# A change to a kernel

A Trainium2 kernel in raw Bass. Each change is traced through the code before it is run; then its result is given, and at the end why.

## The inputs

From the reference program:

~~~python
D_MODEL = 1024
BATCH = 1
SEQ = 512
DEPTH = 1
ATTN_WIDTH = D_MODEL // 2
ATTN_HEAD_DIM = 64
ATTN_QK_DIM = ATTN_HEAD_DIM // 2
ATTN_HEADS = ATTN_WIDTH // ATTN_HEAD_DIM
POOL_WIDTH = D_MODEL // 4
POOL_WINDOWS = (2, 4, 8, 16)
POOL_GROUPS = len(POOL_WINDOWS)
POOL_GROUP_DIM = POOL_WIDTH // POOL_GROUPS
CONV_WIDTH = D_MODEL // 4
CONV_GROUPS = 4
CONV_K = 3
MIX_WIDTH = ATTN_WIDTH + POOL_WIDTH + CONV_WIDTH
IN_WIDTH = 3 * ATTN_WIDTH + POOL_WIDTH + 3 * CONV_WIDTH
D_FF = ((8 * D_MODEL // 3 + 255) // 256) * 256
Q_BLOCK = 128
EPS = 1e-6
N_MEM = 256
BLOCK = 128
FOX_HEADS = 8
FOX_HD = 64
SWA_HEADS = 8
SWA_KV_HEADS = 2
SWA_HD = 64
WINDOW = 128
MEM_HEADS = 4
MEM_HD = 128
N_BRANCH = 3
PEER_HEADS = 8
N_KEYS = 128
N_EXPERTS = N_KEYS * N_KEYS
PEER_QD = 256
PEER_TOPK = 16
PEER_CHUNK = 128
NEG_INF = -1e30
FOX_W = FOX_HEADS * FOX_HD
SWA_W = SWA_HEADS * SWA_HD
SWA_KV_W = SWA_KV_HEADS * SWA_HD
MEM_W = MEM_HEADS * MEM_HD
_drawn_inputs = setup_inputs
def setup_inputs(seed=0):
    out = dict(first_inputs(seed))
    for name, value in second_inputs(seed + 1).items():
        if name != "x":
            out[name + "_2"] = value
    return out
def setup_inputs(seed=0):
    import zlib
    import numpy as np
    out = dict(_drawn_inputs(seed))
    spreads = {}
    factors = {'lambda_q1': 8.0,
     'lambda_k1': 8.0,
     'lambda_q2': 5.238,
     'lambda_k2': 8.0,
     'norm1_g_2': 5.862,
     'b_gate_2': 8.0,
     'fox_q_g_2': 8.0,
     'fox_k_g_2': 8.0,
     'swa_q_g_2': 8.0,
     'swa_k_g_2': 8.0,
     'swa_sinks_2': 37.2,
     'mem_norm_g_2': 8.0,
     'mem_q_g_2': 8.0,
     'mem_k_g_2': 8.0,
     'norm2_g_2': 40.035}
    for name, (base, spread) in spreads.items():
        noise = np.random.default_rng([zlib.crc32(name.encode()), seed]).standard_normal(out[name].shape)
        drawn = base * np.exp(spread * noise) if base else spread * noise
        out[name] = jnp.asarray(drawn.astype(out[name].dtype))
    for name, factor in factors.items():
        out[name] = (out[name] * factor).astype(out[name].dtype)
    return out
~~~

## The kernel

This version passes the check below. Parts that the changes do not touch are left out, as marked.

~~~python
from contextlib import ExitStack
import concourse.bass as bass
from concourse import mybir
P = 128
T = 512
QT = T // P
D = 1024
KD = D // P
DFF = 2816
FT = DFF // P
FFN_GROUPS = (8, 8, 6)
HEADS = 8
HD = 64
# ... lines 14 to 23 left out
SLAB = 2048
# ... lines 25 to 27 left out
ADA_FIRST = 8
# ... lines 29 to 64 left out
TABLES = [("ident", 128), ("mean_all", 128), ("mean_64", 128), ("mean_128", 128), ("distance", 896),
# ... lines 66 to 77 left out
    def take(self, sem, k=1):
        self.count[sem.name] = self.count.get(sem.name, 0) + k
        self.eng.wait_ge(sem, self.count[sem.name])
def build(nc, x_in, stream, cols_in, tables_in, mem_in, keys_in, u_rows, v_rows, out):
    g_dram = nc.dram_tensor("gates_dram", [GB, P, KEYS, GT], F32, kind="Internal").ap()
    gelu_dram = nc.dram_tensor("gelu_dram", [PAIRS, P, 2, TD], F32, kind="Internal").ap()
    with ExitStack() as ctx:
        def sb(name, shape, dt=F32):
            return ctx.enter_context(nc.sbuf_tensor(name, shape, dt))
        def sem(name):
            return ctx.enter_context(nc.semaphore(name))
# ... lines 89 to 101 left out
        raw = sb("raw", [P, 2, SLAB])
# ... lines 103 to 113 left out
        small = sb("small", [P, 88])
# ... lines 115 to 117 left out
        roots = small[:, 56:88]
        two_banks = [ctx.enter_context(nc.psum_tensor(f"banks{2 * i}", [P, 1024], F32)) for i in range(4)]
        bank = [two_banks[i // 2][:, 512 * (i % 2):512 * (i % 2) + 512] for i in range(8)]
# ... lines 121 to 130 left out
        ident, mean_all, mean_64, mean_128 = (tab[:, i * P:(i + 1) * P] for i in range(4))
# ... lines 132 to 134 left out
        S = [at(512 * i, 512) for i in range(8)]
# ... lines 136 to 193 left out
        slab_loaded = [sem("slab_loaded0"), sem("slab_loaded1")]
        ada_loaded = [sem(f"ada_loaded{i}") for i in range(ADA_FIRST)]
        ada_used = sem("ada_used")
        ada_times_c = sem("ada_times_c")
        zero_ready = sem("zero_ready")
        slab_half, v_half = sem("slab_half"), sem("v_half")
        slab_split = sem("slab_split")
        slab_used = sem("slab_used")
        const_loaded, table_loaded = sem("const_loaded"), sem("table_loaded")
        lin_ready = [sem(f"lin_ready{i}") for i in range(4)]
        lin_free = [sem(f"lin_free{i}") for i in range(4)]
        work_ready = [sem(f"work_ready{i}") for i in range(2)]
        work_free = [sem(f"work_free{i}") for i in range(2)]
        turn_ready = [sem(f"turn_ready{i}") for i in range(2)]
        turn_free = [sem(f"turn_free{i}") for i in range(2)]
        act_stage, dve_stage = sem("act_stage"), sem("dve_stage")
        act_step, dve_step = sem("act_step"), sem("dve_step")
        lo_ready = sem("lo_ready")
        gate_ready = sem("gate_ready")
        c_loaded, c_ready = sem("c_loaded"), sem("c_ready")
        square_ready = sem("square_ready")
# ... lines 215 to 220 stand in the diff
        whole_ready = sem("whole_ready")
        hi_ready = sem("hi_ready")
        exp_ready = sem("exp_ready")
        p_ready = sem("p_ready")
        values_used = sem("values_used")
        diff_ready = sem("diff_ready")
        small_ready, small_done = sem("small_ready"), sem("small_done")
        hot_ready, hot_used = sem("hot_ready"), sem("hot_used")
        g_copied, g_stored = sem("g_copied"), [sem("g_stored0"), sem("g_stored1")]
        pair_loaded = [sem("pair_loaded0"), sem("pair_loaded1")]
        gelu_stored = [sem("gelu_stored0"), sem("gelu_stored1")]
        a_ready, gelu_ready, act_ready = sem("a_ready"), sem("gelu_ready"), sem("act_ready")
        act_hi_ready, act_lo_ready = sem("act_hi_ready"), sem("act_lo_ready")
        x_done, stored = sem("x_done"), sem("stored")
        index_ready = sem("index_ready")
        u_gathered, v_gathered = [sem(f"u_gathered{i}") for i in range(U_GOT)], [sem(f"v_gathered{i}") for i in range(V_GOT)]
        u_dotted, v_added = sem("u_dotted"), sem("v_added")
        rows_ready = sem("rows_ready")
# ... lines 239 to 242 left out
        NORMS = {
# ... lines 244 to 247 left out
            "mem": (mem_t, MEM, lambda k: c_("g_mem", k), None, "B"),
            "peer": (X, T, lambda k: c_("g_norm2", k), None, "A"),
        }
        HEAD_NORMS = {
            "subln": ([Ot[:, i, :] for i in range(4)], T, mean_64, lambda i: small[:, 8 + i:9 + i]),
            "fox_q": ([Qt[:, i, :] for i in range(4)], T, mean_64, lambda i: small[:, 16:17]),
            "fox_k": ([Kt[:, i, :] for i in range(4)], T, mean_64, lambda i: c_("g_fox_k")),
            "swa_q": ([Qt[:, i, :] for i in range(4)], T, mean_64, lambda i: small[:, 17:18]),
            "swa_k": ([Kt[:, 0, :]], T, mean_64, lambda i: c_("g_swa_k")),
            "mem_q": ([Qt[:, i, :] for i in range(4)], T, mean_128, lambda i: small[:, 18:19]),
            "mem_k": ([mem_kt[:, i, :] for i in range(4)], MEM, mean_128, lambda i: c_("g_mem_k")),
        }
        def att(kind):
            if kind == "diff":
                return dict(heads=HEADS, parts=2, k0=lambda q: 0, k1=lambda q: QT,
                            q=lambda h, p: (Qt[64 * (h % 2) + 32 * p:64 * (h % 2) + 32 * p + 32, h // 2, :]),
                            k=lambda h, p: (Kt[64 * (h % 2) + 32 * p:64 * (h % 2) + 32 * p + 32, h // 2, :]),
                            v=lambda h, j: V[:, j, HD * h:HD * h + HD], m=HD,
                            o=lambda h: (64 * (h % 2), h // 2, Ot))
            if kind == "fox":
                return dict(heads=HEADS, parts=1, k0=lambda q: 0, k1=lambda q: q + 1,
                            q=lambda h, p: Qt[64 * (h % 2):64 * (h % 2) + 64, h // 2, :],
                            k=lambda h, p: Kt[64 * (h % 2):64 * (h % 2) + 64, h // 2, :],
                            v=lambda h, j: V[:, j, HD * h:HD * h + HD], m=HD,
                            o=lambda h: (64 * (h % 2), h // 2, Ot))
            if kind == "swa":
                return dict(heads=HEADS, parts=1, k0=lambda q: max(q - 1, 0), k1=lambda q: q + 1,
                            q=lambda h, p: Qt[64 * (h // 4):64 * (h // 4) + 64, h % 4, :],
                            k=lambda h, p: Kt[64 * (h // 4):64 * (h // 4) + 64, 0, :],
                            v=lambda h, j: V[:, j, HD * (h // 4):HD * (h // 4) + HD], m=HD,
# ... lines 278 to 282 left out
            return [(h, q) for h in range(a["heads"]) for q in range(QT)]
        BRANCHES = ("fox", "swa", "mem")
        def p_place(kind, u, p, turn0):
            return S[2 + u % 2] if kind == "diff" and p == 0 else bank[6 + (turn0 + u) % 2][:, :]
        L_SLOTS = {_kind: [S[0], S[1]] for _kind in BRANCHES}
        L_SLOTS["diff"] = [S[0], S[1], at(12288, 512), at(12800, 512)]
        recip_counts = at(512 * 6, 1024)
        def ada_rows(slab):
            return slab.rearrange("p (m i) -> p m i", m=2)
        c_rows = c_row.unsqueeze(1).to_broadcast([P, 2, D])
        ada_places = [at(4096 + SLAB * i, SLAB) for i in range(4)] + \
            [t[:, 4 * i:4 * i + 4, :].rearrange("p a b -> p (a b)") for t in (B_plain, B_lo_plain) for i in range(2)]
        c_psum = two_banks[0][:, :]
        tile_signal = []
        def head_root(b, i):
            return bank[(6, 7, 5 - b, 4 + b)[i]]
        @block.sync
        def _(sp):
# ... lines 301 to 313 stand in the diff
            for s in range(ADA_FIRST, N_ADA + 2):
                if s < ADA_FIRST + 2:
                    sp.wait_ge(slab_split, ADA_LATER_AT - 1 + s - ADA_FIRST)
                else:
                    sp.wait_ge(ada_used, s - 1 - ADA_FIRST)
                load_slab(ADA_LATER_AT + s, s % 2)
            tail = (base - N_ADA) % 2
            with sp.Fori(N_ADA + ADA_LATER_AT + 2, base - tail - 1, 2) as s:
                for j in range(2):
                    sp.wait_ge(slab_split, s + (j - 1 - N_ADA))
                    sp.dma_start(raw[:, j, :], stream[s + j, :, :]).then_inc(slab_loaded[j], 16)
            for s in range(base - tail, base):
                sp.wait_ge(slab_split, s - 1 - N_ADA)
                sp.dma_start(raw[:, s % 2, :], stream[s, :, :]).then_inc(slab_loaded[s % 2], 16)
            def value_slab(s, j):
                slot = (base + j) % 2
                sp.wait_ge(slab_split, s + (j + base - N_ADA - 1))
                sp.dma_start(raw[:, slot, :], stream[s + (base + j), :, :]).then_inc(slab_loaded[slot], 16)
            def two_pairs(s, d):
                if s + d:
                    if s:
                        sp.wait_ge(act_ready, s + 2 * d - 2)
                else:
                    for j in range(2):
                        sp.wait_ge(g_stored[j], 8 * STORES * GB)
                for j in range(2):
                    sp.wait_ge(gelu_stored[j], s * 8 + (16 * d + 16))
                sp.dma_start(gelu_in[:, d, :].rearrange("p (s x) -> p s x", s=2),
                             gelu_dram[s + 2 * d:s + 2 * d + 2, :, :, :].rearrange("s p i t -> p s (i t)"))\
                    .then_inc(pair_loaded[d], 16)
                sp.dma_start(g_in[:, d, :].rearrange("p (q x) -> p q x", q=GB),
# ... lines 345 to 355 left out
            for n, q in enumerate((QT - 1, *range(QT - 1))):
                sp.wait_ge(x_done, 2 * n + 2)
                sp.dma_start(out[P * q:P * q + P, :], y_tok[:, q, :]).then_inc(stored, 16)
            sp.wait_ge(stored, 16 * QT)
        @block.gpsimd
        def _(pool):
            def low_of(s):
                pool.tensor_tensor(W_lo[:, s % 2, :], raw[:, s % 2, :], W_hi[:, s % 2, :].bitcast(F32), ALU.subtract)\
                    .then_inc(slab_split, 1)
            def split_whole(s):
                j = s % 2
                pool.wait_ge(slab_loaded[j], (s - j) * 8 + (8 * (N_ADA - ADA_FIRST) + 16))
                pool.wait_ge(slab_used, s - 1)
                pool.tensor_copy(W_hi[:, j, :], raw[:, j, :]).then_inc(slab_half, 1)
                pool.wait_ge(slab_half, s + (IN_PARTS * (PARTS - 1) + 1))
                low_of(s)
            def split(s, j, ada=N_ADA - ADA_FIRST):
                pool.wait_ge(slab_loaded[j], s * 8 + (8 * ada + 16))
                if not isinstance(s, int) or s >= 2:
                    pool.wait_ge(slab_used, s + (j - 1))
                def high(part):
                    cols = slice(PART * part, PART * part + PART)
                    pool.tensor_copy(W_hi[:, j, cols], raw[:, j, cols]).then_inc(slab_half, 1)
                def low(part):
                    cols = slice(PART * part, PART * part + PART)
                    pool.wait_ge(slab_half, s * PARTS + (PARTS * j + part + 1))
                    return pool.tensor_tensor(W_lo[:, j, cols], raw[:, j, cols], W_hi[:, j, cols].bitcast(F32),
# ... lines 383 to 396 left out
            for s in range(ADA_FIRST, N_ADA):
                pool.wait_ge(slab_loaded[s % 2], 8 * (s - s % 2 + ADA_LATER_AT - ADA_FIRST) + 16)
                w = ada_rows(raw[:, s % 2, :])
# ... lines 400 to 423 left out
            for s in range(N_MID + PAIRS + 1, N_MID + 2 * PAIRS + 1):
                if N_MID + PAIRS + 2 <= s < n:
                    p = s - (N_MID + PAIRS)
                    pool.wait_ge(v_half, p - 1)
                    pool.tensor_tensor(v_lo[p % 4], raw[:, s % 2, :], v_hi[p % 4].bitcast(F32), ALU.subtract)\
# ... lines 429 to 433 left out
        def _(pe):
# ... lines 435 to 437 left out
            mm = pe.matmul
# ... lines 439 to 471 left out
            def product(to, pairs):
                n = len(pairs)
                for i, ((lh, ll), (rh, rl)) in enumerate(pairs):
                    mm(to, lh, rh, start=i == 0, stop=False)
                    mm(to, lh, rl, start=False, stop=False)
                    last = mm(to, ll, rh, start=False, stop=i == n - 1)
# ... lines 478 to 492 left out
            def behind_split(which, ks=range(KD), waits=range(KD), n_slabs=1, stride=256, ahead=None):
# ... lines 494 to 496 left out
                for k in ks:
# ... lines 498 to 501 left out
                    for i, b in enumerate(banks):
                        lh, ll = w_tile(slots[i // per_slab], stride * k + P * (i % per_slab))
                        rh, rl = act_tile(which, k)
                        mm(bank[b][:, :], lh, rh, start=k == ks[0], stop=False, skip_group_check=True)
                        mm(bank[b][:, :], lh, rl, start=False, stop=False, skip_group_check=True)
                        last = mm(bank[b][:, :], ll, rh, start=False, stop=k == ks[-1], skip_group_check=True)
# ... lines 508 to 510 left out
                            else:
                                tile_signal.append((slab_used, at_["slab"] - n_slabs + 1 + i // per_slab))
                                last.then_inc(slab_used, 1)
            def tokens_on_partitions(which, n_slabs, blocks, first=0, width=256, beside=iter(())):
                for _ in range(n_slabs):
                    if width == 256:
                        slot = slab()
                    else:
                        slot = (N_ADA + at_["slab"] - 1) % 2
                    for q in range(blocks):
                        b = lin()
                        last = product(bank[b][:, 0:width], [(act_tile(which, k, P * q, P),
                                                              w_tile(slot, 256 * k + first, width)) for k in range(KD)])
                        lin_done(last, b) if q < blocks - 1 else slab_done(last)
                        next(beside, None)
            def norm_sums(name):
                blocks = NORMS[name][1] // P
                b = work()
# ... lines 529 to 535 stand in the diff
                last.then_inc(work_ready[b], 1)
                return b, blocks
            def norm_spread(b, blocks):
                take(root_inverted)
                for q in range(blocks):
                    last = mm(bank[4 + b][:, P * q:P * q + P], roots[:, q:q + 1].to_broadcast([P, P]), ident,
                              start=q == 0, stop=True, skip_group_check=True)
                last.then_inc(root_spread, 1)
            def norm(name):
                norm_spread(*norm_sums(name))
            def head_norm(*names):
                def mean_of(g, mean, n):
                    take(square_ready)
                    b = work()
                    mm(bank[4 + b][:, 0:n], mean, S[g % 2][:, 0:n], start=True, stop=True).then_inc(work_ready[b], 1)
                g = 0
                for name in names:
                    tiles, n, mean, _ = HEAD_NORMS[name]
# ... lines 554 to 556 left out
            def attention(kind):
# ... lines 558 to 562 left out
                def scores(u):
                    h, q = us[u]
                    if kind == "fox" and q == 0:
                        b = work()
                        mm(bank[4 + b][:, :], ident[0:HEADS, h:h + 1].to_broadcast([HEADS, P]), c_heads,
                           start=True, stop=True, skip_group_check=True).then_inc(work_ready[b], 1)
                    for p in range(a["parts"]):
                        b = work()
                        w = P * (a["k1"](q) - a["k0"](q))
                        if kind == "diff":
                            rows = slice(64 * (h % 2) + 32 * p, 64 * (h % 2) + 32 * p + 32)
                            queries, keys_ = act_tile("B", h // 2, P * q, P), act_tile("A", h // 2)
                            product(bank[4 + b][:, :], [([x[rows, :] for x in queries], [x[rows, :] for x in keys_])])\
                                .then_inc(work_ready[b], 1)
                            continue
                        last = mm(bank[4 + b][:, 0:w], a["q"](h, p)[:, P * q:P * q + P],
                                  a["k"](h, p)[:, P * a["k0"](q):P * a["k1"](q)], start=True, stop=kind != "fox",
                                  skip_group_check=True)
                        if kind == "fox":
                            last = mm(bank[4 + b][:, w - P:w], ident, causal, start=False, stop=True,
                                      skip_group_check=True)
                        last.then_inc(work_ready[b], 1)
                def turns(u):
# ... lines 586 to 588 left out
                    for j in range(a["k1"](q) - a["k0"](q)):
                        last = pe.transpose(bank[6 + b][:, P * j:P * j + P], S[4 + u % 2][:, P * j:P * j + P], ident)
                    last.then_inc(turn_ready[b], 1)
                def values(u):
# ... lines 593 to 597 left out
                    for j in range(a["k0"](q), a["k1"](q)):
                        jj = j - a["k0"](q)
                        last = mm(bank[o_bank[h]][row:row + a["m"], P * q:P * q + P], a["v"](h, j),
                                  S[6 + u % 2][:, P * jj:P * jj + P], start=jj == 0, stop=j == a["k1"](q) - 1)
# ... lines 602 to 608 left out
                    for i in range(2 * per_head * q, 2 * per_head * (q + 1)):
# ... lines 610 to 616 left out
                        mm(to, lh, rh, start=k == 0, stop=False, skip_group_check=True)
                        mm(to, lh, rl, start=False, stop=False, skip_group_check=True)
                        last = mm(to, ll, rh, start=False, stop=k == KD - 1, skip_group_check=True)
# ... lines 620 to 626 left out
                def keep_busy(u):
# ... lines 628 to 630 left out
                    for _ in range(BUSY):
                        mm(bank[n % 4][:, :], A_hi[:, 4, 0:P], A_hi[:, 4, :], start=True, stop=True, skip_group_check=True)
# ... lines 633 to 642 left out
            norm("first")
            for _ in range(HEAD_BUSY):
                mm(bank[2][:, :], mean_all, tab[:, :], start=True, stop=True, skip_group_check=True)
            behind_split("A")
            stage()
            features_on_partitions("A", 3)
            features_on_partitions("A", 4)
            pe.wait_ge(diff_ready, 1)
            for g in range(2):
                b = work()
                for r in range(2):
                    last = mm(bank[4 + b][64 * r:64 * r + 64, :], c_("w_pool", 64 * g, 64)[64 * r:64 * r + 64, :],
                              S[g][64 * r:64 * r + 64, :], start=True, stop=True, skip_group_check=True)
                last.then_inc(work_ready[b], 1)
            tokens_on_partitions("A", 2, QT)
            stage()
            attention("diff")
            stage()
            b = work()
# ... lines 662 to 676 stand in the diff
                    last.then_inc(root_spread, 1)
            behind_split("B", ks=(4, 5, 6, 7, 0, 1, 2, 3), waits=range(4), ahead=spread_heads)
            stage()
            features_on_partitions("B", 3)
            norm("ffn")
            stage()
            for n, g in enumerate(FFN_GROUPS):
                if n == 0:
                    behind_split("A")
                    stage()
                features_on_partitions("A", g - (n == 0))
                behind_split("B", ks=range(g))
                stage()
                features_on_partitions("B", 3, kts=g)
                if n == len(FFN_GROUPS) - 1:
                    norm("final")
                stage()
            norm("second")
            stage()
            behind_split("A")
            stage()
            for br in BRANCHES:
                features_on_partitions("A", 1)
                if br == "fox":
                    b = lin()
                    lin_done(product(bank[b][0:HEADS, :], [((wf_hi[:, k, :], wf_lo[:, k, :]), act_tile("A", k))
                                                           for k in range(KD)]), b)
                    beside = head_norm("fox_q", "fox_k")
                    features_on_partitions("A", 2, beside=beside)
                    tokens_on_partitions("A", 2, QT, beside=beside)
                    stage()
                elif br == "swa":
                    beside = head_norm("swa_q", "swa_k")
                    features_on_partitions("A", 1, beside=beside)
                    slot = slab()
                    b = lin()
                    lin_done(product(bank[b][:, :], [(w_tile(slot, 256 * k), act_tile("A", k))
                                                     for k in range(KD)]), b)
# ... lines 715 to 723 stand in the diff
                    tokens_on_partitions("B", 2, MEM // P, beside=beside)
                stage()
                attention(br)
                behind_split("B", ks=range(4), n_slabs=1, stride=512)
                stage()
                stage()
                slot = slab()
                for m in range(4):
                    b = lin()
                    last = product(bank[b][:, :], [(w_tile(slot, 512 * k + P * m), act_tile("B", k))
                                                   for k in range(4)])
                    if m < 3:
                        lin_done(last, b)
                slab_done(last)
                stage()
            behind_split("B")
            stage()
            features_on_partitions("B", 3)
            norm("peer")
# ... lines 743 to 746 left out
            def u_half(s, odd, j, before=N_MID, token=None):
# ... lines 748 to 752 left out
                for k in range(KD):
                    (lh, ll), (rh, rl) = w_tile(slot, D * j + P * k), act_tile("A", k, 0, TD)
                    mm(to, lh, rh, start=k == 0, stop=False)
                    mm(to, lh, rl, start=False, stop=False)
                    last = mm(to, ll, rh, start=False, stop=k == KD - 1)
# ... lines 758 to 765 left out
            for h in range(HEADS):
# ... lines 767 to 771 left out
                for q in range(QT):
                    b = work()
                    for half in range(2):
                        last = mm(bank[4 + b][:, KEYS * half:KEYS * half + KEYS],
                                  peer_q[:, h % 2, half, P * q:P * q + P], keys[:, 2 * h + half, :],
                                  start=True, stop=True)
                    last.then_inc(work_ready[b], 1)
# ... lines 779 to 783 left out
            for k in range(KD):
                hi, lo = act_tile("A", k, TD, P)
                to = h_rows[:, P * k:P * k + P]
                mm(to, hi, ident_r[:, :], start=True, stop=False, skip_group_check=True)
                last = mm(to, lo, ident_r[:, :], start=False, stop=True, skip_group_check=True)
# ... lines 789 to 797 left out
            for q, (with_tokens, between) in enumerate(U_BLOCKS):
                per_half = GT // (2 * with_tokens)
                every = KD // per_half
                with pe.Fori(0, with_tokens - 1, 2) as s:
                    t = s * (2 * per_half)
                    for half in range(4):
                        def token(k):
# ... lines 805 to 810 left out
                            mm(bank[4 + j // 4 % 2][:, P * (j % 4):P * (j % 4) + P], hot[j % HOTS][0],
# ... lines 812 to 818 left out
            for q in (QT - 1, *range(QT - 1)):
                for m in range(KD):
                    last = mm(two_banks[q][:, P * m:P * m + P], X[:, m, P * q:P * q + P], ident, start=m % 4 == 0, stop=False,
                              skip_group_check=True)
                last.then_inc(x_rows_ready, 1)
            def outputs_of(s, i, final=False):
                pe.wait_ge(slab_split, s + (i + N_MID + PAIRS + 1))
                pe.wait_ge(act_lo_ready, s + (i + 1))
                def part(q, half, j):
# ... lines 828 to 831 left out
                    mm(to, lh, rh, start=False, stop=False, skip_group_check=True)
                    mm(to, ll, rh, start=False, stop=False, skip_group_check=True)
                    return mm(to, lh, rl, start=False, stop=final and j == 1, skip_group_check=True)
# ... lines 835 to 852 left out
        def _(act):
# ... lines 854 to 879 left out
            def root(n, to):
                w = at_["work"]
                at_["work"] += 1
                act.wait_ge(work_ready[w % 2], w // 2 + 1)
                act.activation(to[:, 0:n], bank[4 + w % 2][:, 0:n], ACT.Sqrt, bias=small[:, 0:1])\
                    .then_inc(work_free[w % 2], 1)
            def squares(name, ready=None):
                src, n, _, _, _ = NORMS[name]
                step(act.activation(small[:, 40:41], small[:, 0:1], ACT.Sqrt))
                for k in range(KD):
                    if ready:
                        ready(k)
                    if k >= 4:
                        take(square_summed)
                    act.activation(S[k % 4][:, 0:n], src[:, k, :], ACT.Square).then_inc(norm_square, 1)
            def after_residual():
                n0 = at_["tile"]
                skip(KD)
                return lambda k: act.wait_ge(lin_free[(n0 + k) % 4], (n0 + k) // 4 + 1)
            def norm(name):
                src, n, _, shift, to = NORMS[name]
# ... lines 901 to 907 stand in the diff
                        take(whole_ready)
                        act.activation(A_hi[:, k, :], bank[6 + k % 2][:, :], ACT.Identity, bias=shift(k))\
                            .then_inc(hi_ready, 1)
                elif to:
                    split(KD, lambda k: bank[6 + k % 2][:, 0:n], to, n=n)
            def split(tiles, source, to, first=0, n=T):
                for k in range(tiles):
                    take(whole_ready)
                    act.activation((A_hi if to == "A" else B_hi)[:, first + k, 0:n], source(k), ACT.Copy)\
                        .then_inc(hi_ready, 1)
            def head_norm(*names, copied=()):
                tiles = [(t, HEAD_NORMS[name][1]) for name in names for t in HEAD_NORMS[name][0]]
                for i in range(len(tiles) + 1):
                    if i < len(tiles):
                        t, n = tiles[i]
                        if copied:
                            act.wait_ge(lin_free[copied[i] % 4], copied[i] // 4 + 1)
                        act.activation(S[i % 2][:, 0:n], t, ACT.Square).then_inc(square_ready, 1)
                    if i >= 1:
                        if i >= 3:
                            take(normed)
                        root(tiles[i - 1][1], S[2 + (i - 1) % 2])
# ... lines 930 to 933 left out
            def attention(kind):
# ... lines 935 to 941 left out
                for u in range(len(us) + 3):
                    if u < len(us):
                        h, q = us[u]
                        w = P * (a["k1"](q) - a["k0"](q))
                        for p in range(a["parts"]):
# ... lines 947 to 951 left out
                            if kind == "swa":
                                act.activation(small[:, 32 + i % 4:33 + i % 4], c_("sinks", h), ACT.Exp,
                                               bias=small[:, 24 + i % 2:25 + i % 2])
                            places = len(L_SLOTS[kind])
                            act.activation(p_place(kind, u, p, turn0)[:, 0:w], L_SLOTS[kind][i % places][:, 0:w],
                                           ACT.Exp, scale=-1.0, bias=small[:, 24 + i % places:25 + i % places],
                                           accum_out=small[:, 28 + i % 4:29 + i % 4]).then_inc(exp_ready, 1)
                            i += 1
                    if 1 <= u <= len(us):
# ... lines 961 to 967 left out
                        act.activation(S[6 + (u - 1) % 2][:, 0:w], bank[6 + n % 2][:, 0:w], ACT.Copy)\
# ... lines 969 to 975 left out
                    if kind == "diff" and u % 2 and u < len(us):
                        modulation(ADA_FIRST + u // 2)
# ... lines 978 to 980 left out
            def modulation(s):
                act.wait_ge(ada_times_c, s + 1 - ADA_FIRST)
                for m in range(2):
                    w = raw[:, s % 2, D * m:D * m + D]
# ... lines 985 to 997 left out
            norm("first")
# ... lines 999 to 1010 left out
            for i in range(4):
                n = at_["tile"]
                copy_to(Qt[:, i, :], scale=small[:, 12 + i:13 + i])
                act.wait_ge(lin_free[n % 4], n // 4 + 1)
                act.activation(B_hi[:, i, :], Qt[:, i, :], ACT.Copy).then_inc(hi_ready, 1)
            split(2, lambda i: S[4 + i], "B", first=6)
            for i in range(4):
                copy_to(Kt[:, i, :])
            at_["work"] += 2
            for c in range(2):
                for q in range(QT):
                    copy_to(V[:, q, 256 * c:256 * c + 256], width=256)
                if c == 0:
                    split(2, lambda i: S[2 + i], "B", first=4)
            for i in range(4):
                act.activation(A_hi[:, i, :], Kt[:, i, :], ACT.Copy).then_inc(hi_ready, 1)
            act.activation(small[:, 4:6], small[:, 2:4], ACT.Exp).then_inc(small_done, 1)
            loaded()
            stage_end()
            silu_of_c(2)
            attention("diff")
            stage_end()
            for i in range(4):
# ... lines 1034 to 1041 stand in the diff
            stage_end()
            norm("ffn")
            stage_end()
            for g in FFN_GROUPS:
                for i in range(g):
                    tile(lambda b: act.activation(S[i % 2], b[:, :], ACT.Silu))
                    take(whole_ready)
                    skip(1)
                    act.activation(B_hi[:, i, :], S[2 + i % 2], ACT.Copy).then_inc(hi_ready, 1)
                stage_end()
                if g == FFN_GROUPS[-1]:
                    squares("final", after_residual())
                else:
                    skip(8)
                stage_end()
            norm("final")
            load(causal, "causal")
            squares("second", lambda k: take(x_normed))
            stage_end()
            norm("second")
            stage_end()
            for n_br, br in enumerate(BRANCHES):
                if br == "mem":
# ... lines 1065 to 1067 left out
                    squares("mem")
# ... lines 1069 to 1071 left out
                for i in range(4):
                    if br == "mem" and i == 2:
                        norm("mem")
# ... lines 1075 to 1077 left out
                if br == "fox":
# ... lines 1079 to 1081 left out
                    act.activation(forget_ln, forget_exp, ACT.Ln, bias=small[0:HEADS, 1:2]).then_inc(small_done, 1)
# ... lines 1083 to 1119 left out
                o = mem_o if br == "mem" else Ot
                split(4, lambda i: o[:, i, :], "B")
                stage_end()
                for i in range(KD):
                    act.activation(gate_t[i], gate_t[i], ACT.Sigmoid, bias=c_("b_gate", KD * n_br + i))\
# ... lines 1125 to 1131 left out
            norm("peer")
# ... lines 1133 to 1157 left out
            for h in range(HEADS):
                if h >= 2:
                    n = w + QT * (h - 1) - 1
                    act.wait_ge(work_ready[n % 2], n // 2 + 1)
# ... lines 1162 to 1213 left out
            def high(p):
                slab = p + N_MID + PAIRS
                act.wait_ge(slab_loaded[slab % 2], 8 * (slab - slab % 2 + N_ADA - ADA_FIRST) + 16)
                if p >= 4:
                    act.wait_ge(slab_used, slab - 3)
                act.activation(v_hi[p % 4], raw[:, slab % 2, :], ACT.Copy).then_inc(v_half, 1)
# ... lines 1220 to 1240 left out
        def _(dve):
# ... lines 1242 to 1258 left out
            def work():
                w = at_["work"]
                at_["work"] += 1
                dve.wait_ge(work_ready[w % 2], w // 2 + 1)
                return w % 2, w // 2 + 1
            def root_inverse(n, to):
# ... lines 1265 to 1267 left out
                step(dve.reciprocal(to[:, 0:n], to[:, 0:n]))
# ... lines 1269 to 1277 left out
            def norm(name, before=None):
                src, n, gain, shift, to = NORMS[name]
                w = at_["work"]
                at_["work"] += 1
                root = bank[4 + w % 2][:, 0:n]
                hi, lo = (A_hi, A_lo) if to == "A" else (B_hi, B_lo)
                take(root_ready)
                dve.reciprocal(roots[:, 0:n // P], roots[:, 0:n // P]).then_inc(root_inverted, 1)
                if before:
                    before()
                take(root_spread)
                for k in range(KD + 1):
                    if k < KD and to:
                        dve.scalar_tensor_tensor(out=bank[6 + k % 2][:, 0:n], in0=src[:, k, :], scalar=gain(k), in1=root,
                                                 op0=ALU.mult, op1=ALU.mult).then_inc(whole_ready, 1)
                    elif k < KD:
                        dve.scalar_tensor_tensor(out=src[:, k, :], in0=src[:, k, :], scalar=gain(k), in1=root,
                                                 op0=ALU.mult, op1=ALU.mult).then_inc(x_normed, 1)
                    if to and k >= 1:
                        y = bank[6 + (k - 1) % 2][:, 0:n]
                        take(hi_ready)
                        if shift:
                            ins = dve.scalar_tensor_tensor(out=lo[:, k - 1, 0:n], in0=y, scalar=shift(k - 1),
                                                           in1=hi[:, k - 1, 0:n].bitcast(F32),
                                                           op0=ALU.add, op1=ALU.subtract)
                        else:
                            ins = dve.tensor_tensor(lo[:, k - 1, 0:n], y, hi[:, k - 1, 0:n].bitcast(F32), ALU.subtract)
                        if name == "mem":
                            step(ins)
                        else:
                            ins.then_inc(lo_ready, 1)
                            take(lo_ready)
                dve.drain().then_inc(work_free[w % 2], 1)
# ... lines 1311 to 1313 left out
            def head_norm(*names):
                tiles = [(t, HEAD_NORMS[name][1], HEAD_NORMS[name][3](i))
                         for name in names for i, t in enumerate(HEAD_NORMS[name][0])]
                for i, (t, n, gain) in enumerate(tiles):
                    r = S[2 + i % 2]
# ... lines 1319 to 1323 left out
            def attention(kind):
# ... lines 1325 to 1328 left out
                def logits(u):
# ... lines 1330 to 1339 left out
                    for p in range(a["parts"]):
                        places = len(L_SLOTS[kind])
                        L = L_SLOTS[kind][i % places][:, 0:w]
                        top = small[:, 24 + i % places:25 + i % places]
# ... lines 1344 to 1348 left out
                        if kind == "diff":
                            bias, times = dist[:, 384 - P * q:384 - P * q + T], 2.0 ** -(h + 1)
                        elif kind == "fox":
                            bias, times = ck[:, h % 2, 0:w], 1.0
                        elif kind == "swa":
                            bias, first = swa_bias[:, h % 2, 256 - w:256], small[:, 48 + h:49 + h]
                        else:
                            bias = zero[:, :].to_broadcast([P, w])
                        dve.tensor_tensor_reduce(L, bias, s, times, first, ALU.add, ALU.min, top)\
                            .then_inc(work_free[b], 1)
                        i += 1
                def normalise(u):
# ... lines 1361 to 1368 left out
                    sums = small[:, 28 + j % 4:28 + j % 4 + parts]
                    inv = small[:, 36 + 2 * (u % 2):36 + 2 * (u % 2) + parts]
                    if kind == "swa":
                        step(dve.tensor_tensor(sums, sums, small[:, 32 + j % 4:33 + j % 4], ALU.add))
                    step(dve.reciprocal(inv, sums))
                    p0 = p_place(kind, u, 0, n0)
                    if kind == "diff":
                        p1 = p_place(kind, u, 1, n0)
                        step(dve.tensor_scalar(p1, p1, inv[:, 1:2], small[:, 6:7], ALU.mult, ALU.mult))
                        dve.scalar_tensor_tensor(out=S[4 + u % 2], in0=p0, scalar=inv[:, 0:1], in1=p1,
                                                 op0=ALU.mult, op1=ALU.add).then_inc(p_ready, 1)
                    else:
                        dve.tensor_scalar(S[4 + u % 2][:, 0:w], p0[:, 0:w], inv, None, ALU.mult).then_inc(p_ready, 1)
# ... lines 1382 to 1389 left out
            step(dve.memset(small[:, :], 0.0))
            dve.memset(small[:, 0:1], EPS)
            dve.memset(small[:, 1:2], 1.0)
            for h in range(HEADS):
                rows = slice(64 * (h % 2), 64 * (h % 2) + 64)
                dve.memset(small[rows, 12 + h // 2:13 + h // 2], -(2.0 ** (h + 1)) * 32 ** -0.5)
# ... lines 1396 to 1406 left out
            for i in range(2):
                step(dve.tensor_tensor(S[5][:, 32 * i:32 * i + 32], lam[:, 64 * i:64 * i + 32],
                                       lam[:, 64 * i + 32:64 * i + 64], ALU.mult))
            dve.tensor_reduce(small[:, 2:4], S[5][:, 0:64].rearrange("p (i n) -> p i n", i=2), AX, ALU.add)\
                .then_inc(small_ready, 1)
            dve.tensor_scalar(small[:, 8:12], c_("g_subln", 0, 4), 1.0 - LAMBDA_INIT, None, ALU.mult)
            dve.tensor_scalar(small[:, 16:17], c_("g_fox_q"), -(HD ** -0.5), None, ALU.mult)
            dve.tensor_scalar(small[:, 48:56], c_("sinks", 0, 8), -1.0, None, ALU.mult)
            dve.tensor_scalar(small[:, 17:18], c_("g_swa_q"), HD ** -0.5, None, ALU.mult)
            dve.tensor_scalar(small[:, 18:19], c_("g_mem_q"), P ** -0.5, None, ALU.mult)
# ... lines 1417 to 1423 left out
            first_modulations(*range(1, ADA_FIRST - 1))
            def first_modulation():
                first_modulations(ADA_FIRST - 1)
                step(dve.drain())
                n = 2 * ADA_FIRST
# ... lines 1429 to 1431 left out
            norm("first", first_modulation)
# ... lines 1433 to 1451 left out
            for i in range(2):
                w = [c_("conv", 2 * k + i) for k in range(3)]
                y = S[4 + i]
# ... lines 1455 to 1461 left out
            split(2, lambda i: S[4 + i], "B", first=6, followed=False)
            take(table_loaded, 2 * 16)
            for g in range(2):
# ... lines 1465 to 1471 left out
                for r, sums in ((0, a), (1, b)):
                    rows = slice(64 * r, 64 * r + 64)
                    step(dve.tensor_tensor(S[g][rows, :], sums[rows, 8:8 + T], recip_cnt[g][rows, :], ALU.mult))
                    step(dve.tensor_tensor(S[g][rows, :], S[g][rows, :], u[rows, 8:8 + T], ALU.subtract))
            dve.drain().then_inc(diff_ready, 1)
            for g in range(2):
                b, n = work()
                dve.tensor_scalar(S[2 + g], bank[4 + b][:, :], c_("pool_scale", g), None, ALU.mult)\
                    .then_inc(work_free[b], 1)
                dve.wait_ge(work_free[b], n)
                dve.drain().then_inc(whole_ready, 1)
            split(2, lambda i: S[2 + i], "B", first=4, followed=False)
            split(4, lambda i: Kt[:, i, :], "A", followed=False)
            take(small_done)
            step(dve.tensor_tensor(small[:, 7:8], small[:, 5:6], small[:, 4:5], ALU.subtract))
            dve.tensor_scalar(small[:, 6:7], small[:, 7:8], -LAMBDA_INIT, None, ALU.add)
            stage_end()
            attention("diff")
            take(ada_used, N_ADA - ADA_FIRST)
            n = 2 * ADA_FIRST
            step(dve.tensor_tensor(mod[:, n:48], mod[:, n:48], c_("b_ada", n, 48 - n), ALU.add))
            gain(1, "g_ffn")
# ... lines 1494 to 1501 stand in the diff
                    o = Ot[:, i, :]
                    dve.scalar_tensor_tensor(out=o, in0=o, scalar=small[:, 8 + i:9 + i], in1=head_root(w % 2, i)[:, :],
                                             op0=ALU.mult, op1=ALU.mult).then_inc(whole_ready, 1)
                if i >= 1:
                    rest(i - 1, Ot[:, i - 1, :], "B", 0)
            dve.drain().then_inc(work_free[w % 2], 1)
            stage_end()
            def residual(gate=None):
                for m in range(KD):
                    if gate is None:
                        tile(lambda b: dve.tensor_tensor(X[:, m, :], b[:, :], X[:, m, :], ALU.add))
                    else:
                        tile(lambda b: dve.scalar_tensor_tensor(out=X[:, m, :], in0=b[:, :],
                                                                scalar=mod[:, gate + m:gate + m + 1],
                                                                in1=X[:, m, :], op0=ALU.mult, op1=ALU.add))
            residual(16)
            stage_end()
            norm("ffn")
            stage_end()
            for g in FFN_GROUPS:
                for i in range(g):
# ... lines 1523 to 1525 left out
                    tile(lambda b: dve.tensor_tensor(S[2 + i % 2], S[i % 2], b[:, :], ALU.mult))
                    dve.wait_ge(lin_free[(n + 1) % 4], (n + 1) // 4 + 1)
                    dve.drain().then_inc(whole_ready, 1)
                    rest(i, S[2 + i % 2], "B", 0)
# ... lines 1530 to 1532 left out
            norm("final")
            stage_end()
            norm("second")
            stage_end()
            for br in BRANCHES:
# ... lines 1538 to 1553 left out
                else:
                    norm("mem")
# ... lines 1556 to 1561 left out
                o = mem_o if br == "mem" else Ot
# ... lines 1563 to 1566 left out
                for i in range(KD):
# ... lines 1568 to 1571 left out
                    else:
                        tile(lambda b: dve.tensor_tensor(S[2], gate_t[i], b[:, :], ALU.mult))
                        dve.wait_ge(lin_free[n % 4], n // 4 + 1)
                        step(dve.tensor_tensor(merged[:, i, :], merged[:, i, :], S[2], ALU.add))
# ... lines 1576 to 1582 left out
            norm("peer")
# ... lines 1584 to 1648 left out
            step(dve.reciprocal(gsum, gsum))
# ... lines 1650 to 1736 left out
def _stream(i):
# ... lines 1738 to 1743 left out
    slabs.extend(ada[:ADA_FIRST])
# ... lines 1745 to 1750 left out
    assert len(slabs) == ADA_FIRST + ADA_LATER_AT
    slabs.extend(ada[ADA_FIRST:])
# ... lines 1753 to 1763 left out
    w_o = [i["w_fox_o_2"][0],
           i["w_swa_o_2"][0].reshape(HEADS, HD, D)[pairs].reshape(HEADS * HD, D), i["w_mem_o_2"][0]]
    for n, br in enumerate(("fox", "swa", "mem")):
        if br == "fox":
            columns(w, 0, 1536)
        elif br == "swa":
            columns(w[:, 1544:2056].reshape(D, HEADS, HD)[:, pairs].reshape(D, HEADS * HD))
# ... lines 1771 to 1807 left out
def _tables():
    import numpy as np
    p = np.arange(P)[:, None]
    out = {"ident": np.eye(P), "mean_all": np.full((P, P), 1.0 / D), "mean_128": np.full((P, P), 1.0 / P),
           "mean_64": (p // 64 == np.arange(P)[None] // 64) / 64.0,
# ... lines 1813 to 1843 left out
~~~

## The check

Each version is built for the chip and then run in the instruction-level simulator with its race detector on. The run must end, and the outputs must be finite and agree with the reference within bounds. A version can fail by a data race, a semaphore race, a deadlock, NaN or inf, wrong values, a read of memory that it has not written, or a refusal by the build. The simulator fills memory that was never written with NaN and refuses most reads of bytes that still belong to an earlier tile.

## Change 1, to the kernel above

~~~diff
--- before.py
+++ after.py
@@ -215,6 +215,7 @@
         norm_square = sem("norm_square")
         square_summed = sem("square_summed")
         root_ready = sem("root_ready")
+        heads_summed = sem("heads_summed")
         root_inverted, root_spread = sem("root_inverted"), sem("root_spread")
         x_normed = sem("x_normed")
         normed = sem("normed")
@@ -301,13 +302,14 @@
             base = N_ADA + N_MID + PAIRS
             sp.dma_start(c_row, cols_in[:, N_COLS:N_COLS + D]).then_inc(c_loaded, 16)
             for s in range(ADA_FIRST):
+                if s == ADA_FIRST - 2:
+                    sp.dma_start(raw[:, 0, :], stream[ADA_FIRST, :, :]).then_inc(slab_loaded[0], 16)
                 sp.dma_start(ada_places[s], stream[s, :, :]).then_inc(ada_loaded[s], 16)
                 if s == 0:
                     sp.dma_start(X[:, :, :], x_in.rearrange("(k p) t -> p k t", p=P)).then_inc(const_loaded, 16)
             def load_slab(n, place):
                 sp.dma_start(raw[:, place, :], stream[n, :, :]).then_inc(slab_loaded[place], 16)
-            for s in range(ADA_FIRST, ADA_FIRST + 2):
-                load_slab(s, s % 2)
+            load_slab(ADA_FIRST + 1, 1)
             for s in range(2, ADA_LATER_AT):
                 sp.wait_ge(slab_split, s - 1)
                 load_slab(ADA_FIRST + s, s % 2)
@@ -529,7 +531,7 @@
                 for k in range(KD):
                     take(norm_square)
                     for q in range(blocks):
-                        last = mm(bank[4 + b][:, q:q + 1], S[k % 4][:, P * q:P * q + P], mean_all[:, 0:1],
+                        last = mm(bank[4 + b][:, P * q:P * q + P], S[k % 4][:, P * q:P * q + P], mean_all,
                                   start=k == 0 and q == 0, stop=k == KD - 1, skip_group_check=True)
                     if k < 4:
                         last.then_inc(square_summed, 1)
@@ -662,15 +664,16 @@
             for i in range(4):
                 take(square_ready)
                 for q in range(QT):
-                    last = mm(bank[4 + b][:, 8 * i + 2 * q:8 * i + 2 * q + 2], S[i][:, P * q:P * q + P], mean_64[:, 0:P:HD],
-                              start=i == 0 and q == 0, stop=True, skip_group_check=True)
-            last.then_inc(work_ready[b], 1)
+                    last = mm(head_root(b, i)[:, P * q:P * q + P], S[i][:, P * q:P * q + P], mean_64,
+                              start=q == 0, stop=True, skip_group_check=True)
+                last.then_inc(heads_summed, 1)
             def spread_heads():
-                take(root_inverted)
                 for i in range(4):
                     for q in range(QT):
                         for r in range(2):
                             at_head = 8 * i + 2 * q + r
+                            if q + r == 0:
+                                take(root_inverted)
                             last = mm(head_root(b, i)[HD * r:HD * r + HD, P * q:P * q + P],
                                       roots[:, at_head:at_head + 1].to_broadcast([P, HD]), ident,
                                       start=q == 0, stop=True, skip_group_check=True)
@@ -715,9 +718,8 @@
                     next(beside)
                     tokens_on_partitions("A", 1, QT, first=P, width=P, beside=beside)
                 else:
-                    sums = norm_sums("mem")
+                    norm("mem")
                     features_on_partitions("A", 1)
-                    norm_spread(*sums)
                     stage()
                     beside = head_norm("mem_q", "mem_k")
                     features_on_partitions("B", 2, n=MEM, beside=beside)
@@ -901,7 +903,7 @@
                 w = at_["work"]
                 at_["work"] += 1
                 act.wait_ge(work_ready[w % 2], w // 2 + 1)
-                act.activation(roots[:, 0:n // P], bank[4 + w % 2][:, 0:n // P], ACT.Sqrt, bias=small[:, 0:1])\
+                act.activation(roots[:, 0:n // P], bank[4 + w % 2][:, 0:n:P], ACT.Sqrt, bias=small[:, 0:1])\
                     .then_inc(root_ready, 1)
                 if to and shift:
                     for k in range(KD):
@@ -1034,8 +1036,10 @@
                 act.activation(S[i], Ot[:, i, :], ACT.Square).then_inc(square_ready, 1)
             w = at_["work"]
             at_["work"] += 1
-            act.wait_ge(work_ready[w % 2], w // 2 + 1)
-            act.activation(roots, bank[4 + w % 2][:, 0:32], ACT.Sqrt, bias=small[:, 0:1]).then_inc(root_ready, 1)
+            for i in range(4):
+                take(heads_summed)
+                act.activation(roots[:, 8 * i:8 * i + 8], head_root(w % 2, i)[:, 0:T:HD], ACT.Sqrt, bias=small[:, 0:1])\
+                    .then_inc(root_ready, 1)
             split(4, lambda i: Ot[:, i, :], "B")
             stage_end()
             squares("ffn", after_residual())
@@ -1494,8 +1498,9 @@
             stage_end()
             w = at_["work"]
             at_["work"] += 1
-            take(root_ready)
-            dve.reciprocal(roots, roots).then_inc(root_inverted, 1)
+            for i in range(4):
+                take(root_ready)
+                dve.reciprocal(roots[:, 8 * i:8 * i + 8], roots[:, 8 * i:8 * i + 8]).then_inc(root_inverted, 1)
             for i in range(5):
                 if i < 4:
                     take(root_spread)
~~~

### Trace

1. The diff, in order.
 - Semaphores: `heads_summed` is new.
 - Sync queue: slab `stream[ADA_FIRST]` into `raw[:, 0, :]` is issued before `ada_places[6]`; the two-trip loop becomes `load_slab(ADA_FIRST + 1, 1)`.
 - PE `norm_sums`: output goes from one column `q:q + 1` to `P * q:P * q + P` of `bank[4 + b]`; the moving operand is all of `mean_all`.
 - PE head sums: output moves from `bank[4 + b]` columns 0..31 to `head_root(b, i)`; `last.then_inc(work_ready[b], 1)` gives way to `heads_summed` per `i`; `take(root_inverted)` runs per `i`.
 - PE mem branch: `norm_sums` and `norm_spread` are joined before `features_on_partitions("A", 1)`.
 - ACT `norm`: reads `0:n:P`.
 - ACT heads: waits on `heads_summed`, four roots of 8 columns, four `root_ready`; the `work_ready` wait is gone.
 - DVE heads: four takes of `root_ready`, four reciprocals, four `root_inverted`.

2. Sync hunk. Could `slab_loaded[0]` or `raw` change meaning? ADA_FIRST = 8, so at s = 6 slab 8 goes to half 0 with +16, and after the loop slab 9 goes to half 1 with +16. Both halves get the same bytes and counts as the old loop, which ran s = 8, 9. The next load into half 0 (s = 2, slab 10) still follows `sp.wait_ge(slab_split, s - 1)`, that is 1. `raw` is its own `sb("raw", ...)`, and nothing earlier in the sync program touches it. Closed.

3. `norm_sums` values. For k = 0, q = 0 `start` is true. The Trainium skill's PSUM page says this clears the bits of the whole 2 KiB bank over the written quadrants. For q = 1..3 at k = 0 the bits of columns 128..511 are clear, so the write overwrites; for k = 1..7 it accumulates. Four blocks of 128 fp32 fill exactly 512 columns, one bank. Every column in block q holds the token mean, since `mean_all` is constant 1/D. ACT reads `0:512:128`, four columns 0, 128, 256, 384, matching `roots[:, 0:4]`; for mem, n = 256 gives two. Closed on values.

4. Does the spread in `norm_spread` overwrite sums before ACT reads them? ACT's Sqrt increments `root_ready`, DVE's `take(root_ready)` precedes the reciprocal that increments `root_inverted`, and PE's `take(root_inverted)` precedes the first spread matmul. `S[k % 4]` is still guarded by `square_summed`, incremented by the last matmul of each k < 4. Closed.

5. Head sums, values and banks. `head_root(b, i)` is bank 6, 7, 5 - b, 4 + b. The stationary operand is `S[i]` for 128 tokens, the moving operand `mean_64` 128 wide, so the output at columns 128q + 64r holds head r's mean. ACT reads `0:T:HD`, eight columns, index 2q + r, into `roots[:, 8i:8i + 8]`; the spread reads `8 * i + 2 * q + r`. These agree.
 Are banks 6, 7 and 5 - b free at the sums? They were used by `attention("diff")`. PE runs `stage()` between that and `b = work()`, and ACT and DVE run `stage_end()` after their attention. The bodies of these two are left out; nothing printed shows a reader of those banks after the boundary and before the sums.

6. Heads, ordering among engines. PE writes bank 7 while ACT reads bank 6: separate banks. For each i: matmul, `heads_summed`, ACT root, `root_ready`, DVE reciprocal, `root_inverted`, PE spread. `roots` slices of 8 columns are disjoint between ACT at i + 1 and DVE at i. Spread i overwrites its bank only after `root_inverted` number i + 1, which implies ACT finished reading it. Counts: `root_ready` 4 given, 4 taken; `root_inverted` 4 given, 4 taken (only q = r = 0 takes); `heads_summed` 4 and 4. `root_spread` still increments once per i. Closed.

7. The removed increment. Which waits counted on `work_ready[b]`? PE still calls `b = work()`; ACT and DVE still execute `w = at_["work"]` and `at_["work"] += 1`. Waits are absolute: ACT's `norm` uses `act.wait_ge(work_ready[w % 2], w // 2 + 1)`. One increment per work number is therefore required. Let the head sums be work number w0 with b = w0 % 2. Before it, `work_ready[b]` has received w0 // 2 increments. Formerly w0 added one, giving w0 // 2 + 1. Now the loop has only `last.then_inc(heads_summed, 1)`, and `spread_heads` increments only `root_spread`. So the value stays at w0 // 2.

8. Could another printed increment make up for it? The whole span from `for i in range(4)` through `last.then_inc(root_spread, 1)` is printed, and none of it names `work_ready`. The following `behind_split` and `features_on_partitions` calls feed lin tiles; some of their lines are left out, but their visible signals are `slab_used` and `tile_signal`, and the ACT and DVE code for those stages consumes lin tiles, not work numbers.

9. Following the later waits. PE `norm("ffn")` is work w0 + 1 on the other parity, whose count is untouched: ACT waits for (w0 + 1) // 2 + 1 and gets it. Up to `norm("final")` the FFN loop uses lin tiles only. PE `norm("final")` is w0 + 2, the same parity as w0. PE's `work()` can go on, since DVE still issues `dve.drain().then_inc(work_free[w % 2], 1)` for w0. PE sums eight squares and increments `work_ready[b]` to w0 // 2 + 1. ACT in `norm("final")` waits for (w0 + 2) // 2 + 1 = w0 // 2 + 2. One short. PE then sits in `take(root_inverted)`, DVE in `take(root_ready)`, ACT in the `work_ready` wait. The next increment of that semaphore lies behind PE's wait, so the cycle cannot break. With a sample w0 = 40: received 20 + 0 + 1 = 21, needed 22.

10. Mem branch, briefly. PE's spread now waits for ACT's root, which ACT issues at i = 2, after copying two tiles that PE made in the preceding `features_on_partitions("A", 1)`. The ACT side closes; DVE's surrounding lines are left out. The run does not reach this branch.

11. Forecast. Steps 2 to 6 hold in values and order as far as printed. The certain fault is the missing `work_ready[b]` increment with both consumers still advancing their work number. It is met on every schedule at the "final" norm, before the mem branch. ACT, DVE and PE should wait for ever there; no earlier race or wrong read was found.

Verdict before the run: it deadlocks (chance of passing: 4 in 100).

### Result

The version deadlocked.

~~~text
DeadlockException: Deadlock detected!
simulate(): machine quiescent with 34 timeline(s) still parked — deadlock:
  core 0 I-12703: parked on SemWait { wait: SyncWait { sync_type: semaphore, id: 128, ant_name: Some("work_ready1"), wait_mode: sem_ge_imm, wait_value: Some(35), wait_reg: None }, receive_overhead_ns: 8 }
  core 0 I-15851: parked on SemWait { wait: SyncWait { sync_type: semaphore, id: 146, ant_name: Some("root_ready"), wait_mode: sem_ge_imm, wait_value: Some(7), wait_reg: None }, receive_overhead_ns: 7 }
  core 0 I-20174: parked on SemWait { wait: SyncWait { sync_type: semaphore, id: 115, ant_name: Some("slab_split"), wait_mode: sem_ge_reg, wait_value: None, wait_reg: Some("SP_tmp_121") }, receive_overhead_ns: 0 }
[cut]
~~~

## Trying a fix

Steps 7 and 9 found it: I-12703, `work_ready1` at 35, is ACT's "final" wait (w = 69, w0 = 67); `root_ready` at 7 is DVE's. The cut message names SP waiting behind. The repair supplies head work's increment on its last sum, and ACT waits on it there.

~~~diff
--- before.py
+++ after.py
@@ -667,5 +667,5 @@
                     last = mm(head_root(b, i)[:, P * q:P * q + P], S[i][:, P * q:P * q + P], mean_64,
                               start=q == 0, stop=True, skip_group_check=True)
-                last.then_inc(heads_summed, 1)
+                last.then_inc(heads_summed if i < 3 else work_ready[b], 1)
             def spread_heads():
                 for i in range(4):
@@ -1038,5 +1038,8 @@
             at_["work"] += 1
             for i in range(4):
-                take(heads_summed)
+                if i < 3:
+                    take(heads_summed)
+                else:
+                    act.wait_ge(work_ready[w % 2], w // 2 + 1)
                 act.activation(roots[:, 8 * i:8 * i + 8], head_root(w % 2, i)[:, 0:T:HD], ACT.Sqrt, bias=small[:, 0:1])\
                     .then_inc(root_ready, 1)
~~~

Three sums signal `heads_summed` and the fourth signals `work_ready[b]`, so each work number again gives one increment and the wait for 35 is met. ACT still waits for each sum before its root, and `root_ready` keeps four counts. The remaining risk is the earlier mem spread, hidden by the deadlock: ACT reaches its root after two tiles already made, but DVE's neighbouring lines are left out. Chance of passing: 88 in 100.

The patched version passed the check.

The run confirms that the missing increment was the whole fault the check could see; the patched version was not run on a chip. The patch cures the fault: all four roots still follow their own sums, so it gives up no overlap and no part of the change. Dropping the work number on PE, ACT and DVE together, and DVE's `work_free` increment with it, would also balance the counts. It would lose whatever wait on `work_free` PE's `work()` makes; the body of `work()` is left out. The joined `norm("mem")` passed too, though no run tested a hunk alone.

## Why change 1 failed

The rule comes from the code: waits on `work_ready` are absolute, so each work number taken must give one increment. Before the change, `last.then_inc(work_ready[b], 1)` after the head sums gave it. A chip would hang too (not run); the Trainium skill's page on debugging hangs lists unsatisfiable semaphore waits as a cause.

The trace in hindsight. The forecast was right, and by the real cause. Step 7 decided it, and step 9 followed it to "final". Step 9's sample `w0 = 40` is only an example of the shortfall of one.

Steps 5, 8 and 10 leaned on left-out lines: the bodies of `stage()` and `stage_end()`, parts of the later stages, and DVE's mem lines. The deadlock settles step 8's doubt about a replacement increment. It comes before the mem branch, so only the patched version's run reaches that branch. The patched version keeps the early slab load, the wider sums, the bank choice and the joined `norm("mem")`, and the check finds no fault in them.

To carry over. When a producer's signal moves to a new semaphore, check whether the old one is waited on by absolute counts derived from a shared work number; each number still taken must still give its increment.
